# A change to a kernel

A Trainium2 kernel in raw Bass. Each change is traced through the code before it is run; then its result is given, and at the end why.

## The inputs

From the reference program:

~~~python
D_MODEL = 1024
BATCH = 1
SEQ = 256
DEPTH = 2
GRID_W = 64
N_Q_HEADS = 8
N_KV_HEADS = 2
HEAD_DIM = 64
Q_BLOCK = 128
ROPE_THETA = 10000.0
ATTN_WIDTH = N_Q_HEADS * HEAD_DIM
KV_WIDTH = N_KV_HEADS * HEAD_DIM
SGU_GROUPS = 8
SGU_WIDTH = 512
SGU_GROUP_DIM = SGU_WIDTH // SGU_GROUPS
SGU_CHUNK = 128
Q_END = ATTN_WIDTH
K_END = Q_END + KV_WIDTH
V_END = K_END + KV_WIDTH
Z_END = V_END + 2 * SGU_WIDTH
GA_END = Z_END + D_MODEL
IN_COLS = GA_END + D_MODEL
N_EXPERTS = 64
TOP_K = 8
N_GROUPS = 8
TOPK_GROUPS = 4
EXPERT_FF = 256
SHARED_FF = 256
ROUTED_SCALE = 2.5
MOE_BLOCK = 128
ALPHA = (2 * DEPTH) ** 0.25
BETA = (8 * DEPTH) ** -0.25
CTX_LEN = 256
N_MIXERS = 2
N_ATT = (DEPTH + 1) // 2
N_RWKV = DEPTH // 2
ATT_Q_HEADS = D_MODEL // HEAD_DIM
ATT_KV_HEADS = ATT_Q_HEADS // 4
ATT_GROUP = ATT_Q_HEADS // ATT_KV_HEADS
WINDOW = 128
BLOCK = 128
ROPE_BASE = 10000.0
RWKV_HEADS = D_MODEL // HEAD_DIM
DECAY_LORA = 64
ICLR_LORA = 64
GATE_LORA = 128
D_FF = 4 * D_MODEL
def setup_inputs(seed=0):
    out = dict(first_inputs(seed))
    for name, value in second_inputs(seed + 1).items():
        if name != "x":
            out[name + "_2"] = value
    return out
def setup_inputs(seed=0):
    import zlib
    import numpy as np
    out = dict(_drawn_inputs(seed))
    spreads = {}
    factors = {'q_scale': 8.0,
     'k_scale': 8.0,
     'sgu_ln_g': 8.0,
     'sgu_ln_b': 8.0,
     'b_spatial': 8.0,
     'w_branch_a': 2.785,
     'att_q_gain_2': 8.0,
     'att_k_gain_2': 8.0,
     'att_sink_2': 8.0,
     'rwkv_w1_2': 5.009,
     'rwkv_w2_2': 4.826,
     'rwkv_gn_g_2': 2.769,
     'rwkv_gn_b_2': 28.036}
    for name, (base, spread) in spreads.items():
        noise = np.random.default_rng([zlib.crc32(name.encode()), seed]).standard_normal(out[name].shape)
        drawn = base * np.exp(spread * noise) if base else spread * noise
        out[name] = jnp.asarray(drawn.astype(out[name].dtype))
    for name, factor in factors.items():
        out[name] = (out[name] * factor).astype(out[name].dtype)
    return out
~~~

## The kernel

This version passes the check below. Parts that the changes do not touch are left out, as marked.

~~~python
import math
from itertools import chain, groupby
from contextlib import ExitStack
import numpy as np
import concourse.bass as bass
from concourse import mybir
from concourse.alu_op_type import AluOpType as ALU
ACT = mybir.ActivationFunctionType
F32 = mybir.dt.float32
F32R = mybir.dt.float32r
AX = mybir.AxisListType.X
ALPHA = 4.0 ** 0.25
NRING = 5
NEXTRA = 7
NAPART = 4
NROUND = 7680
NAHEAD = 3
FORMS = {1: (128,), 2: (64, 64), 3: (64, 32, 32)}
PLAN = (2, 2, 3, 3, 3, 1, 2, 2, 3, 1, 3, 3, 3, 3, 1, 3, 2, 3, 3, 3, 3, 1, 3, 3, 2, 3)
FIRST = (16, 17, 18, 19)
NR = len(PLAN)
NQ = NR // 2
# ... lines 23 to 34 left out
ARENA = 35144
EXPM05 = math.exp(-0.5)
class Values:
    def __init__(self):
        self.known, self.counting = {}, True
    def __getitem__(self, key):
        return self.known.get(key, (None, 1)) if self.counting else self.known[key]
    def last(self, *keys):
        return max((self[k] for k in keys), key=lambda x: x[1])
class Signal:
    def __init__(self, sem, at):
        self.sem, self.at, self.n = sem, at, 0
    def __call__(self, key=None, by=1):
# ... lines 48 to 55 left out
class Banks:
    def __init__(self, tiles):
        self.tiles, self.of = tiles, {}
        self.restart()
    def restart(self):
        self.freed, self.turn, self.among = [() for _ in self.tiles], 0, range(8)
    def take(self, key, *freed):
        i = self.among[self.turn % len(self.among)]
        self.turn += 1
        return self.hold(i, key, *freed)
    def hold(self, i, key, *freed):
        old, self.freed[i], self.of[key] = self.freed[i], freed, self.tiles[i]
        return self.tiles[i], old
class Slots:
    def __init__(self, tiles, places, landed):
        self.places, self.tiles, self.landed, self.of, self.at = places, tiles, landed, {}, {}
        self.restart()
    def restart(self):
        self.used, self.turn, self.size = [() for _ in self.tiles], 0, NRING
    def take(self, key, used):
        i = self.turn % self.size
        self.turn = i + 1
        old, self.used[i], self.of[key], self.at[key] = self.used[i], used, self.tiles[i], self.places[i]
        return i, self.tiles[i], old
# ... lines 80 to 88 left out
class ScalarSteps:
    def __init__(self, e, done):
        self.e, self.done = e, done
    def act(self, out, in_, func, key=None, bias=0.0, scale=1.0, accum=None):
        more = {} if accum is None else {"accum_out": accum}
        self.e.wait_ge(*self.done.now())
        self.e.activation(out, in_, func, bias=bias, scale=scale, **more).then_inc(*self.done(key))
    def cp(self, out, in_, key=None):
        self.act(out, in_, ACT.Copy, key)
    def fma(self, out, in_, scale, bias, key=None):
        self.act(out, in_, ACT.Identity, key, bias=bias, scale=scale)
class VectorSteps:
    def __init__(self, e, done):
        self.e, self.done = e, done
    def tt(self, out, a, b, op, key=None):
        self.e.wait_ge(*self.done.now())
        self.e.tensor_tensor(out, a, b, op).then_inc(*self.done(key))
    def stt(self, out, a, s, b, op0, op1, key=None):
        self.e.wait_ge(*self.done.now())
        self.e.scalar_tensor_tensor(out, a, s, b, op0, op1).then_inc(*self.done(key))
    def ts(self, out, a, s1, s2, op0, op1, key=None):
# ... lines 110 to 112 left out
    def fma(self, out, in_, scale, bias, key=None):
        self.ts(out, in_, scale, bias, ALU.mult, ALU.add, key)
    def red(self, out, a, op, key=None):
        self.e.wait_ge(*self.done.now())
        self.e.tensor_reduce(out, a, AX, op).then_inc(*self.done(key))
    def rcp(self, out, a, key=None):
        self.e.wait_ge(*self.done.now())
        self.e.reciprocal(out, a).then_inc(*self.done(key))
    def cp(self, out, a, key=None):
        self.e.wait_ge(*self.done.now())
        self.e.tensor_copy(out, a).then_inc(*self.done(key))
    def ms(self, out, value, key=None):
        self.e.wait_ge(*self.done.now())
        self.e.memset(out, value).then_inc(*self.done(key))
    def top8(self, out, a, key=None):
        self.e.wait_ge(*self.done.now())
        self.e.max(out, a).then_inc(*self.done(key))
    def drop8(self, out, vals, a, imm, key=None):
        self.e.wait_ge(*self.done.now())
        self.e.match_replace(out, vals, a, imm).then_inc(*self.done(key))
    def bns(self, out, a, key=None):
        self.e.wait_ge(*self.done.now())
        self.e.bn_stats(out, a).then_inc(*self.done(key))
    def bna(self, out, a, key=None):
        self.e.wait_ge(*self.done.now())
        self.e.bn_aggr(out, a).then_inc(*self.done(key))
    def scan(self, out, a, b, key=None):
# ... lines 140 to 148 left out
    ins = None
    for i, (a, b) in enumerate(pairs):
        ins = pe.matmul(out, a, b, start=start and i == 0, stop=stop and i == len(pairs) - 1)
    return ins
def program(nc, D, out):
    ctx = ExitStack()
    with ctx:
        def sb(name, n):
            return ctx.enter_context(nc.sbuf_tensor(name, [128, n], F32))
        at = Values()
        signals, reached = [], {}
        def signal(name):
            signals.append(Signal(ctx.enter_context(nc.semaphore(name)), at))
            return signals[-1]
        with nc.sbuf_tensor("rounded", [128, NROUND], F32R) as rounded:
            pass
        arena = sb("arena", ARENA + NRING * 2048)
        XS = sb("XS", 2048)
        ident = sb("ident", 128)
        ones = sb("ones", 128)
        eps5 = sb("eps5", 1)
        eps6 = sb("eps6", 1)
        epsg = sb("epsg", 1)
        cond = sb("cond", 8 * 4)
        condr = sb("condr", 8 * 32)
        mod1 = sb("mod1", 2 * 32)
        mod2 = sb("mod2", 2 * 96)
# ... lines 176 to 181 stand in the diff
        flags = ctx.enter_context(nc.sbuf_tensor("flags", [128, 320], mybir.dt.int32))
        psum = Banks([ctx.enter_context(nc.psum_tensor(f"ps{i}", [128, 512], F32)) for i in range(8)])
# ... lines 184 to 187 left out
        made = signal("pe_made")
        acted = signal("act_did")
        formed = signal("dve_did")
        filled = signal("pool_did")
# ... lines 192 to 196 left out
        tiles = [arena[:, o:o + 2048] for o in place]
        weights = Slots(tiles, place, [signal(f"landed{i}") for i in range(NRING + NEXTRA)])
        VO = D["voff"]
# ... lines 200 to 202 left out
        mv2 = mod2[:, :].rearrange("p (l v k s) -> p l v k s", l=2, v=6, k=8)
        XC = gates
        X = [XS[:, :].rearrange("p (k t) -> p k t", k=8), XC[:, :].rearrange("p (k t) -> p k t", k=8)]
# ... lines 206 to 209 left out
        def vec(name, n=8):
            o = VO[name]
            return vecs[:, o:o + n]
        def keep_warm(pe, b, n):
            for _ in range(n):
                pe.matmul(b[:, 0:256], ident[:, :], condr[:, 0:256], start=True, stop=True)
# ... lines 216 to 222 left out
        def load(sp, key, used, src, parts=None, also=()):
# ... lines 224 to 230 left out
            sp.dma_start(dst, src).then_inc(*weights.landed[i](key, 16))
        def freed(pe, old):
            for key in old:
                reach(pe, *at[key])
        def reach(pe, sem, n):
            if reached.get(sem, 0) < n:
                pe.wait_ge(sem, n)
                reached[sem] = n
# ... lines 239 to 251 left out
        def partial_dve(dve, do, n):
# ... lines 253 to 256 left out
            for k in (2 * q, 2 * q + 1):
                src = w[:, k % 2 * 1024:k % 2 * 1024 + 1024]
# ... lines 259 to 277 left out
        def mods_dve(dve, do, u):
            l, v = VECTORS[u]
            dve.wait_ge(*at["mod sums", u])
            if v in (2, 5):
                dve.wait_ge(*at["gate bias", l, v])
# ... lines 283 to 306 left out
        def later_dve(dve, do, i):
            for m in range(len(LATER_AT)):
                if LATER_AT[m] == i:
# ... lines 310 to 312 left out
                    if q == 0 and w > 1:
                        dve.wait_ge(*at["later rows", w - 2])
                    for k in (2 * q, 2 * q + 1):
                        src = piece[:, k % 2 * 1024:k % 2 * 1024 + 1024]
# ... lines 317 to 322 left out
        def later_mods_pe(pe, i):
            for w in range(len(LATER)):
                if ROWS_AT[w] == i:
# ... lines 326 to 333 left out
                    ins.then_inc(*made(("later rows", w)))
# ... lines 335 to 342 left out
        def later_mods_dve(dve, do, i):
            for w in range(len(LATER)):
                if ROWS_AT[w] == i:
                    dve.wait_ge(*at["later rows", w])
# ... lines 347 to 349 left out
                if TURNS_AT[w] == i:
                    l, v = LATER[w]
                    view = psum.of["later turned", w][:, 0:256].rearrange("p (c j s r) -> p j c s r", c=2, j=4, s=2)[:, :, :, :, 0]
                    bias = vecs[:, VO[f"b2_{l}"] + v * 8:VO[f"b2_{l}"] + v * 8 + 8].rearrange("p (j c) -> p j c", c=2)
# ... lines 354 to 357 left out
        class Pump:
            def __init__(self, opens, closes=None):
                self.opens, self.closes, self.open, self.next = opens, closes, None, 0
# ... lines 361 to 377 left out
        def pe_pump(pe):
            def opens(n, blk, l, v, q):
# ... lines 380 to 387 left out
                ins.then_inc(*made(("ada rows", n)))
# ... lines 389 to 398 left out
        def dve_pump(dve):
            do = VectorSteps(dve, formed)
            def opens(n, blk, l, v, q):
                if n > 1:
                    dve.wait_ge(*at["ada turned", n - 2])
                dve.wait_ge(*at["ada rows", n])
# ... lines 405 to 419 left out
        def turned_pe(pe, l, which, ready):
# ... lines 421 to 424 left out
            if l or which:
                keep_warm(pe, psum.of["turned", l, which, 0], 7 if which else 14)
                spare, old = psum.take(("turned warm", l, which))
# ... lines 428 to 452 left out
        LN = [small[:, 16:40].rearrange("p (t s c) -> p t s c", t=2, s=2), small[:, 48:52].rearrange("p (t c) -> p t c", t=2),
# ... lines 454 to 490 left out
            def __init__(self, name, spans, q, k, v, PP, PT, RR, out, mask=None, sinks=None):
                self.name, self.spans, self.q, self.k, self.v, self.out = name, spans, q, k, v, out
                self.mask, self.sinks, self.n = mask, sinks, len(spans) // 2
                w = 256 * max(spans)
                self.P = [PP[:, i * w:i * w + w] for i in range(8)]
                self.PT = [[[p[:, (g * 2 + x) * 512:(g * 2 + x) * 512 + 512] for x in range(2)] for g in range(max(spans))]
                           for p in PT]
                self.RR = [RR[:, i * 512:i * 512 + 512] for i in range(2)]
                self.top, self.low, self.sums, self.rest = (small[:, o:o + 64] for o in (200, 264, 328, 392))
# ... lines 500 to 640 left out
        def attend_act(act, H):
            do, name = ScalarSteps(act, acted), H.name
            for i in range(H.n + 2):
                for x in range(2):
                    h = 2 * i + x
                    for t in range(2):
                        if i < H.n:
# ... lines 648 to 652 left out
                            do.act(H.weights_of(h, t), H.scores_of(h, t), ACT.Exp, (name, "p", h, t), bias=H.low[:, n:n + 1],
                                   scale=0.125, accum=H.sums[:, n:n + 1])
# ... lines 655 to 672 left out
        def ended(eng, name, *others):
            for other in others:
                eng.wait_ge(*at["end", name, other])
# ... lines 676 to 678 left out
        class MixerMemory:
            def __init__(self):
                (self.hT, self.PQ, self.PQt, self.Z, self.GS, self.qT, self.kT, self.oaT, self.obT, self.yT,
                 self.PP, self.PT, self.gain, self.tabs, self.sg, self.sbv, self.lg, self.lb, self.ws, self.TM) = carve(
                    0, 2048, 1536, 1280, 2048, 4096, 1024, 512, 1024, 1024, 2048, 8 * 256, 2 * 512, 640, 256,
                    512, 512, 1024, 1024, 1024, 1536)
                self.hv = self.hT.rearrange("p (k t) -> p k t", k=8)
                self.PQv = self.PQ.rearrange("p (t n) -> p t n", t=2)
                self.Zv = self.Z.rearrange("p (t n) -> p t n", t=2)
                self.GSv = self.GS.rearrange("p (m t) -> p m t", m=16)
                self.q4 = self.PQv[:, :, 0:640].rearrange("p t (h d) -> p t h d", h=10)
                self.t4 = self.PQt.rearrange("p (t h d) -> p t h d", t=2, h=10)
                self.tb = self.tabs.rearrange("p (c t d) -> p c t d", c=2, t=2)
                self.g3 = self.gain.rearrange("p (h d) -> p h d", h=10)
                self.qv = self.qT.rearrange("p (a t) -> p a t", a=4)
                self.kv = self.kT.rearrange("p (a t) -> p a t", a=2)
                self.oav = self.oaT.rearrange("p (a t) -> p a t", a=4)
                self.obv = self.obT.rearrange("p (c t) -> p c t", c=4)
                self.yv = self.yT.rearrange("p (c t) -> p c t", c=8)
                self.wsv = self.ws.rearrange("p (g i) -> p g i", g=8)
        M = MixerMemory()
# ... lines 700 to 717 left out
        def gate_bias(pool, l, v):
            if l:
                ended(pool, ("mixer" if v == 2 else "moe", 0), "dve")
            pool.dma_start(gate[v // 3], D["b_gate"][l][(v // 3) * 1024:(v // 3) * 1024 + 1024].partition_broadcast(128)) \
                .then_inc(*tables[f"gate_bias_{v}"](("gate bias", l, v), 16))
# ... lines 723 to 743 left out
        def mixer_pe(pe, pump, l):
# ... lines 745 to 786 left out
            for a in range(3):
                b, old = psum.take(("qkT", l, a), ("qkT out", l, a))
                freed(pe, old)
                for s in range(2):
                    for t in range(2):
                        if a < 2:
                            src = M.q4[:, t, 4 * a + 2 * s:4 * a + 2 * s + 2, :].rearrange("p h d -> p (h d)")
                        else:
                            src = M.TM[:, t * 256 + s * 128:t * 256 + s * 128 + 128]
# ... lines 796 to 872 left out
        def mixer_dve(dve, pump, l):
# ... lines 874 to 912 left out
            dve.wait_ge(*at["sgu root", l])
# ... lines 914 to 956 left out
        class ExpertMemory:
            def __init__(self):
                (self.hT, self.lg, self.lb, xe0, xe1, self.HA, self.HX, sw0, sw1, self.Gt, self.GtR, self.sc, self.sl,
                 self.mk, self.gt, self.gm, self.gs, self.sid, self.order, self.scaled) = carve(
# ... lines 961 to 966 stand in the diff
                self.mkT, self.GtT = xe1[0:64, 0:256], xe1[0:64, 256:512]
                self.keys, self.moved, self.at = xe1[0:64, 512:576], xe1[0:64, 576:640], xe1[0:64, 640:642]
# ... lines 969 to 980 left out
        E = ExpertMemory()
        ACC = 4
        def over(eng, done, l, block):
# ... lines 984 to 990 left out
            with eng.Else():
                if n:
                    eng.wait_ge(done.sem, n)
                eng.sem_inc(done.sem, done.n - n)
# ... lines 995 to 1002 left out
        def rounds(l):
            for p in range(-1, NR):
                Q = (p + 3) // 2 if p % 2 else (p + 2) // 2
                ks = (range(4) if p % 2 else range(4, 8)) if Q < NQ else ()
                yield p, p + 1 if p < NR - 1 else None, Q, ks
        def moe_pool(pool, l):
            ended(pool, ("mixer", l), "pe", "act", "dve")
            pool.dma_start(E.order, D["order"]).then_inc(*tables["order"](("order", l), 16))
            pool.dma_start(E.lg, D["ln2_g"][l].partition_broadcast(128)).then_inc(*tables["moe"](None, 16))
            pool.dma_start(E.lb, D["ln2_b"][l].partition_broadcast(128)).then_inc(*tables["moe"](("moe", l), 16))
        def expert_rows(eng, name, l, e, first=FIRST):
# ... lines 1014 to 1037 left out
        def moe_pe(pe, l):
# ... lines 1039 to 1065 left out
            pe.matmul(b[:, n:2 * n], ones[:, :], E.mk[:, o:o + n], start=False, stop=True).then_inc(*made(("first places", l)))
# ... lines 1067 to 1112 left out
            def places():
# ... lines 1114 to 1120 left out
                pe.matmul(b[:, 128:192], ones[:, :], E.mk[:, 64:128], start=False, stop=True).then_inc(*made(("places", l)))
            for p, new, Q, ks in rounds(l):
# ... lines 1123 to 1228 left out
                def add(nh):
                    reach(pe, *at["yl", l, p, nh])
                    for t in range(2):
                        for y_ in (E.YH, E.YL):
                            ins = pe.matmul(psum.tiles[ACC + t * 2 + nh][:, :], E.ST[p % 2][:, t * 128:t * 128 + 128],
# ... lines 1234 to 1239 stand in the diff
                    if ks:
                        gather(Q, ks[2 * nh], 2 + nh)
# ... lines 1242 to 1246 left out
        def moe_act(act, l):
# ... lines 1248 to 1253 left out
            act.wait_ge(*at["ln", ("mixer", l), 1])
# ... lines 1255 to 1263 left out
            def gather(Q, k):
                act.wait_ge(*at["xe", l, Q, k - k % 2])
                do.fma(E.XE[Q % 2][:, k * 256:k * 256 + 256],
                       psum.of["xe", l, Q, k - k % 2][:, k % 2 * 256:k % 2 * 256 + 256],
                       mod1[:, o + 8 + k:o + 9 + k], mod1[:, o + k:o + k + 1], ("xe out", l, Q, k))
# ... lines 1269 to 1274 stand in the diff
                        y = slice(nh * 512, nh * 512 + 512)
                        do.cp(E.YH[:, y], E.YF[:, y], ("yh", l, p, nh))
                if new is not None:
# ... lines 1278 to 1290 left out
                if new == LATE:
                    act.wait_ge(*at["flags", l])
# ... lines 1293 to 1298 stand in the diff
            for r in (2 * Q, 2 * Q + 1):
                for w, same in groupby(zip(places_of(r), columns_of(r)), lambda c: c[1][1] - c[1][0]):
# ... lines 1301 to 1308 left out
        def moe_dve(dve, l):
# ... lines 1310 to 1401 left out
            for p, new, Q, ks in rounds(l):
# ... lines 1403 to 1410 left out
                if p >= 0:
                    for nh in range(2):
                        dve.wait_ge(*at["yd", l, p, nh])
                        if p:
# ... lines 1415 to 1420 stand in the diff
                        do.tt(E.YL[:, y], E.YF[:, y], f32(E.YH[:, y]), ALU.subtract, ("yl", l, p, nh))
                if new is not None:
# ... lines 1423 to 1449 left out
            dve.wait_ge(*at["moe", l])
            for nh in range(2):
                dve.wait_ge(*at["added", l, NR - 1, nh])
                for t in range(2):
                    do.bns(LN[0][:, t, nh, :], psum.tiles[ACC + t * 2 + nh][:, :])
                    if nh:
                        ln_stats(do, ("moe", l), t)
# ... lines 1457 to 1468 stand in the diff
            freed(pe, old)
            reach(pe, *at[key, "squared", s])
            group(pe, b[:, 0:256], [(ones[:, :], sq[:, k, :]) for k in range(8)]).then_inc(*made((key, "squares", s)))
        def norm_act(act, do, key, l, which, s, sq, R, AB, dst_of, *waits):
            x = X[s]
            for w in waits:
                act.wait_ge(*w)
            do.act(sq, x, ACT.Square, (key, "squared", s))
            norm_root(act, do, key, s, R)
            norm_scale(act, do, key, l, which, s, sq, AB, dst_of)
        def norm_root(act, do, key, s, R):
            act.wait_ge(*at[key, "squares", s])
            do.act(R, psum.of[key, "squares", s][:, 0:256], ACT.Sqrt, (key, "root", s), bias=eps6[:, 0:1],
                   scale=1.0 / 1024)
        def norm_scale(act, do, key, l, which, s, sq, AB, dst_of):
            ab = AB[:, s * 8:s * 8 + 8]
            act.wait_ge(*at[key, "scaled", s])
            for k in range(1, 8, 2):
                do.fma(dst_of(s, k), sq[:, k, :], ab[:, k:k + 1], mv2[:, l, 3 * which, k, s:s + 1], (key, "normed", s, k))
        def norm_dve(dve, do, key, l, which, s, sq, R, AB, dst_of):
            norm_factor(dve, do, key, l, which, s, R, AB)
            norm_rest(dve, do, key, l, which, s, sq, R, AB, dst_of)
        def norm_factor(dve, do, key, l, which, s, R, AB):
            ab = AB[:, s * 8:s * 8 + 8]
            do.stt(ab, mv2[:, l, 3 * which + 1, :, s], 1.0, vec(f"n{which + 1}g{l}"), ALU.add, ALU.mult)
            dve.wait_ge(*at[key, "root", s])
# ... lines 1495 to 1500 left out
        def eighths_act(act, do, key, l, which, streams, m, added):
# ... lines 1502 to 1509 left out
            for k in range(1, 8, 2):
                for s in streams:
                    act.wait_ge(*at[key, "scaled", s, k // 2])
                    do.fma(m.dst_of(s, k), m.sq[s][:, k, :], m.AB[:, s * 8 + k:s * 8 + k + 1],
                           mv2[:, l, 3 * which, k, s:s + 1], (key, "normed", s, k))
        def eighths_pe(pe, key, streams, m):
            banks = []
# ... lines 1517 to 1520 left out
            for k in range(8):
                for s, b in zip(streams, banks):
                    reach(pe, *at[key, "squared", s, k])
                    ins = pe.matmul(b[:, 0:256], ones[:, :], m.sq[s][:, k, :], start=k == 0, stop=k == 7)
                    if k == 7:
                        ins.then_inc(*made((key, "squares", s)))
        def eighths_dve(dve, do, key, l, which, streams, m):
            for s in streams:
                norm_factor(dve, do, key, l, which, s, m.Rs[s], m.AB)
            for q in range(4):
                f = slice(2 * q, 2 * q + 2)
                for s in streams:
                    do.tt(m.sq[s][:, f, :], X[s][:, f, :], bc(m.Rs[s], 1, 2), ALU.mult, (key, "scaled", s, q))
                for s in streams:
                    k = 2 * q
                    do.fma(m.dst_of(s, k), m.sq[s][:, k, :], m.AB[:, s * 8 + k:s * 8 + k + 1],
                           mv2[:, l, 3 * which, k, s:s + 1], (key, "normed", s, k))
        def normed(eng, key, s):
            eng.wait_ge(*at[key, "normed", s, 6])
            eng.wait_ge(*at[key, "normed", s, 7])
# ... lines 1541 to 1550 left out
        class MlpMemory:
            def __init__(self, nseg):
# ... lines 1553 to 1559 left out
                else:
                    tokens, sq, rs, ab, x, ring, left, temps, rows, spread, diag = (
# ... lines 1562 to 1580 left out
            def dst_of(self, s, k):
                j, e = k // 2, k % 2
                part = self.raw[j // self.per][:, e, :, j % self.per, :]
                return part[:, s, :] if self.n == 256 else part
# ... lines 1585 to 1668 left out
        def rows_pe(pe, n):
# ... lines 1670 to 1680 left out
            ins.then_inc(*made(("rows", n)))
# ... lines 1682 to 1712 left out
        def mlp_act(act, l, nseg, before):
# ... lines 1714 to 1716 left out
            def squares(i):
# ... lines 1718 to 1732 left out
            if l:
                for n in range(6):
                    act.wait_ge(*at["rows", n])
# ... lines 1736 to 1783 left out
        def left_dve(dve, do, l, q):
# ... lines 1785 to 1787 left out
            dve.wait_ge(*at["squared", l, j + 1])
# ... lines 1789 to 1794 left out
        def tokens_dve(dve, do, l, nseg):
            m = MLP[l]
            for s in range(nseg):
                dve.wait_ge(*at[("mlp", l), "normed", s, 7])
# ... lines 1799 to 1816 left out
        def mlp_dve(dve, pump, l, nseg, before):
# ... lines 1818 to 1860 left out
            else:
                for t, h, c in ((0, 1, c12), (1, 0, c21)):
                    dve.wait_ge(*at["rows out", 2 + 2 * t + h])
                    do.tt(c, c, m.spread[h], ALU.mult)
                    do.tt(m.rows[t][h], c, m.rows[t][h], ALU.add, ("row", t, h))
        def rows_pool(pool):
            do, m, (c11, _, _, c22) = VectorSteps(pool, filled), MLP[1], results(1)
            pool.wait_ge(*at["rows out", 5])
# ... lines 1869 to 1872 left out
        def rows_sp(sp):
            for t, h in ((0, 0), (1, 1), (0, 1), (1, 0)):
                sp.wait_ge(*at["row", t, h])
# ... lines 1876 to 1879 left out
        class AttentionMemory:
            def first(self, h):
                return 1 - h // 16
            def __init__(self):
                (self.hT, self.PQ, self.tm, self.qT, self.kT, self.PP, self.PT, self.gain, self.tabs, own, self.mask, self.sk,
                 self.R, self.AB, self.TM) = carve(
                    0, 4096, 6144, 5120, 4096, 2048, 4096, 1024, 128, 256, 512, 512, 16, 256, 16, 2048, end=ARENA - 4096)
# ... lines 1887 to 1893 stand in the diff
                self.t4 = self.tm.rearrange("p (t h d) -> p t h d", t=4, h=20)
                self.tb = self.tabs.rearrange("p (c t d) -> p c t d", c=2, t=2)
                self.own = own.rearrange("p (m c t d) -> p m c t d", m=2, c=2, t=2)
                self.qv = v8(self.qT)
                self.kv = self.kT.rearrange("p (a t) -> p a t", a=4)
                self.ov = v8(self.oT)
                self.mk = self.mask.rearrange("p (t n) -> p t n", t=2)
# ... lines 1901 to 1906 stand in the diff
                                           B.first(h) * 256 + t * 128:B.first(h) * 256 + t * 128 + 128],
                         lambda h: B.kv[64 * (h % 2):64 * (h % 2) + 64, h % 16 // 4, B.first(h) * 256:512],
                         lambda h, c: B.PQv[:, B.first(h) * 2 + c, 1280 + 64 * (h % 16 // 4):1344 + 64 * (h % 16 // 4)],
                         B.PP, (B.tm[:, 0:2048], B.tm[:, 2048:4096]), B.PT,
                         lambda j: B.ov[:, j % 4 * 2:j % 4 * 2 + 2, B.first(4 * j) * 256:B.first(4 * j) * 256 + 256], B.mk, B.sk)
        def attention_pool(pool):
            ended(pool, ("moe", 1), "pe")
            pool.dma_start(B.gain, D["gain2"].partition_broadcast(128)).then_inc(*tables["attention"](None, 16))
# ... lines 1915 to 1920 stand in the diff
            load(sp, "ctx", ("columns", 1, 3), D["ctx"].rearrange("(t p) n -> p t n", p=128), 2)
            for i in QKV:
                load(sp, ("wqkv", i), ("qkv", i, 1), D["wqkv"][i])
            weights.size = NRING
            for _ in range(32):
# ... lines 1926 to 1945 stand in the diff
                        ins = pe.transpose(b[:, kk * 256 + t * 128:kk * 256 + t * 128 + 128], sv[:, t, k * 128:k * 128 + 128],
                                           ident[:, :])
                ins.then_inc(*made(("columns", s, k2)))
# ... lines 1949 to 1967 stand in the diff
                b, old = psum.take(("qkv", i, t), ("qkv out", i, t))
                freed(pe, old)
# ... lines 1970 to 1973 left out
                ins.then_inc(*made(("qkv", i, t)))
            for a in TURNS:
# ... lines 1976 to 1978 left out
                for t in range(4):
                    if a < 8:
                        src = B.q4[:, t, 2 * a:2 * a + 2, :].rearrange("p h d -> p (h d)")
                    else:
                        src = B.TM[:, t * 512 + (a - 8) * 128:t * 512 + (a - 8) * 128 + 128]
# ... lines 1984 to 1990 left out
            def projected(mt, s, *done):
# ... lines 1992 to 1995 left out
                c = mt % 2 * 128
# ... lines 1997 to 2002 stand in the diff
                    projected(OUT_AT.index((i, x)), 1, "context")
# ... lines 2004 to 2009 left out
        def attention_act(act):
            do = ScalarSteps(act, acted)
            act.wait_ge(*at["yf", 1, NR - 1, 1])
# ... lines 2013 to 2029 stand in the diff
                           ("qkv squares", i, t))
                do.cp(B.PQv[:, t, i * 256:i * 256 + 256], psum.of["qkv", i, t][:, 0:256], ("qkv out", i, t))
# ... lines 2032 to 2035 left out
            for a in TURNS[1::2]:
                act.wait_ge(*at["qkT 2", a])
                do.cp(B.qv[:, a, :] if a < 8 else B.kv[:, a - 8, :], psum.of["qkT 2", a][:, :], ("qkT 2 out", a))
            attend_act(act, b_heads())
            end("attention", "act", acted)
        def attention_dve(dve, pump):
# ... lines 2042 to 2054 stand in the diff
                return (w_[:, :, :, 0, :], w_[:, :, :, 1, :]) if n == 2 else (w_[:, :, 0, :], w_[:, :, 1, :])
            dve.wait_ge(*at["attention"])
            do.ts(B.sk, B.sk, -1.0, None, ALU.mult, None)
            for m in range(2):
                g = B.gain[:, 64 * m:64 * m + 64]
                do.tt(B.own[:, m, 0], B.tb[:, 0], bc(g, 1, 2), ALU.mult)
                for n in range(2):
# ... lines 2062 to 2067 stand in the diff
                ss = sums_of(i, t)
                dve.wait_ge(*at["qkv squares", i, t])
                do.red(ss, y, ALU.add, ("head sums", i, t))
                dve.wait_ge(*at["qkv out", i, t])
# ... lines 2072 to 2078 left out
                dve.wait_ge(*at["head root", i, t])
                do.rcp(ss, ss)
                do.tt(x, x, bc(ss, 2, 64), ALU.mult, ("roped 2", i, t) if i < 4 else None)
                if i == 4:
                    do.cp(B.TM[:, t * 512:t * 512 + 512].rearrange("p (g r d) -> p g r d", g=4, r=2), bc(x, 2, 2),
                          ("roped 2", 4, t))
            for a in TURNS[0::2]:
# ... lines 2086 to 2091 stand in the diff
                    dve.wait_ge(*at["attended", mt, 1])
# ... lines 2093 to 2098 stand in the diff
            end("attention", "dve", formed)
        READS = (0, 0, 256), (1, 64, 256), (1, 0, 64)
        READ_AT = 3, 1, 0
        PARTS = slice(128, 256), slice(0, 128)
        class ScanMemory:
            def __init__(self):
# ... lines 2105 to 2132 left out
            def dst_of(self, s, k):
                return self.h[:, k, :]
# ... lines 2135 to 2141 left out
        R = ScanMemory()
        class ScanBuffers:
            def __init__(self, d):
                (AR, BK, C, Ep, pc, GB, GK, GL0, GL1, Xn, Xt, Y, BN, KN, VN) = carve(
                    R.base + d * 9240, 1024, 1024, 512, 520, 16, 1024, 1024, *[512] * 8)
                self.AR, self.BK, self.GB, self.GK = (
                    a.rearrange("p (a e t) -> p a e t", a=8, e=2) for a in (AR, BK, GB, GK))
                self.GL = [v8(GL0), v8(GL1)]
                self.Xn, self.Xt, self.Y, self.C = (v8(a) for a in (Xn, Xt, Y, C))
                self.BKN, self.VU = [v8(BN), v8(KN)], [v8(VN), self.C]
                self.T, self.U1 = self.GL[0], self.Xn
                self.Ep = v8(Ep)
                self.after, self.until = (self.Ep[:, :, d:d + 64], self.Ep[:, :, 1 - d:65 - d])
                self.pc = [pc[:, i * 8:i * 8 + 8] for i in range(2)]
                c0 = d * 512
                self.mG = R.cs[:, c0:c0 + 128].rearrange("p (e t) -> p e t", e=2)
                self.level = [R.cs[:, c0 + 128 + 64 * i:c0 + 192 + 64 * i] for i in range(6)]
                self.I = R.cs[:, 1024:1088]
# ... lines 2160 to 2212 left out
        def features_pe(pe, s):
            def lora(name, src, m, n, low, nd):
# ... lines 2215 to 2219 left out
                group(pe, b[0:n, 0:256], [(w[:, k, :], src[:, k, :]) for k in range(8)]).then_inc(*made(("low " + name, s)))
# ... lines 2221 to 2250 left out
            ins.then_inc(*made(("kk sums", s)))
# ... lines 2252 to 2277 left out
        def spread_pe(pe, key, rows, ready, warm=0):
# ... lines 2279 to 2289 left out
        def spread_dve(dve, do, key, dst, done=None):
# ... lines 2291 to 2303 left out
        def features_act(act, s, before):
# ... lines 2305 to 2324 left out
            act.wait_ge(*at["kk sums", s])
# ... lines 2326 to 2365 left out
        def mix(do, s, m, dst, ks=range(8)):
# ... lines 2367 to 2962 left out
        def root_act(act, do, r):
            act.wait_ge(*at["var sums", r])
            do.act(R.var[r], banked(r, psum.of["var sums", r], 1)[:, 0, :], ACT.Sqrt, ("var root", r), bias=epsg[:, 0:1],
                   scale=1.0 / 64)
# ... lines 2967 to 3100 left out
            def root_act(self, act, do, part):
                act.wait_ge(*at["half squares", part])
                do.act(self.m.Rs[0][:, PARTS[part]], psum.of["half squares", part][:, 0:128], ACT.Sqrt, ("half root", part),
                       bias=eps6[:, 0:1], scale=1.0 / 1024)
# ... lines 3105 to 3294 left out
        weights.fresh = None
        for engine in (sync, tensor, scalar, vector, pool):
            engine(rehearsal)
        at.counting = False
# ... lines 3299 to 3321 left out
    I = {k: np.asarray(v) for k, v in I.items()}
# ... lines 3323 to 3383 left out
    bias = 63.0 - np.arange(64)
    bias[list(FIRST)] = 2.0 ** 20 * (len(FIRST) - np.arange(len(FIRST)))
# ... lines 3386 to 3391 left out
    row, col = (t // 64 - 2).astype(np.float32), (t % 64 - 32).astype(np.float32)
# ... lines 3393 to 3465 left out
~~~

## The check

Each version is built for the chip and then run in the instruction-level simulator with its race detector on. The run must end, and the outputs must be finite and agree with the reference within bounds. A version can fail by a data race, a semaphore race, a deadlock, NaN or inf, wrong values, a read of memory that it has not written, or a refusal by the build. The simulator fills memory that was never written with NaN and refuses most reads of bytes that still belong to an earlier tile.

## Change 1, to the kernel above

~~~diff
--- before.py
+++ after.py
@@ -176,6 +176,7 @@
         vecs = sb("vecs", D["vecs"].shape[1])
         stage = sb("stage", 2 * 256)
         halves = sb("halves", 64)
+        norms = sb("norms", 24)
         small = sb("small", 512)
         routing = sb("routing", 832)
         gates = sb("gates", 2 * 1024)
@@ -961,6 +962,8 @@
                     NROUND, 2048, 1024, 1024, 2048, 2048, 1024, 1024, 512, 512, 130, 130, 128, 128, 128, 256, 16, 128, 128,
                     353, 128, end=ARENA - NEXTRA * 2048)
                 self.YF = arena[:, 5120:6144]
+                o = NROUND + 2048 + 1024 + 1024 + 2048 + 2048
+                self.last = arena[:, o:o + 2048]
                 self.rank_at, self.key_row, self.caps, self.iota = (
                     self.order[:, i:j] for i, j in ((0, 64), (64, 128), (128, 192), (192, 320)))
                 self.key_col, self.index = self.order[:, 320:321], self.order[:, 321:353]
@@ -1234,6 +1237,8 @@
                                             y_[:, nh * 512:nh * 512 + 512], start=p == 0 and y_ is E.YH,
                                             stop=p == NR - 1 and y_ is E.YL)
                     ins.then_inc(*made(("added", l, p, nh)))
+                if l and p == NR - 1:
+                    SCALED[1].columns_pe(pe, range(4))
                 if p >= 0:
                     add(0)
                 for nh in range(2):
@@ -1269,6 +1274,10 @@
             for k in (0, 1, 4, 5):
                 gather(0, k)
             for p, new, Q, ks in rounds(l):
+                if l and p == NR - 1:
+                    act.wait_ge(*at["ctx"])
+                    SCALED[1].root_act(act, do)
+                    SCALED[1].diagonal_act(act, do)
                 if p >= 0:
                     for nh in range(2):
                         act.wait_ge(*at["yf", l, p, nh])
@@ -1293,6 +1302,8 @@
                     over(act, over_act, l, block)
                 for k in ks[0:2]:
                     gather(Q, k)
+            if l:
+                SCALED[1].normed_act(act, do, range(8))
             ln_act(act, do, ("moe", l))
             end(("moe", l), "act", acted)
         def alike(Q):
@@ -1415,6 +1426,8 @@
                             dve.wait_ge(*at["added", l, p - 1, nh])
                         do.stt(E.YF[:, nh * 512:nh * 512 + 512], psum.of["yd", l, p, nh][:, :], E.ws[p % 2], gate[1][:, nh * 512:nh * 512 + 512],
                                ALU.mult, ALU.mult, ("yf", l, p, nh))
+                        if l and p == NR - 1 and nh == 0:
+                            SCALED[1].factors_dve(dve, do)
                     for nh in range(2):
                         y = slice(nh * 512, nh * 512 + 512)
                         dve.wait_ge(*at["yh", l, p, nh])
@@ -1457,12 +1470,12 @@
             for t in range(2):
                 for nh in range(2):
                     f = slice(nh * 512, nh * 512 + 512)
-                    do.stt(E.hT[:, t * 1024 + nh * 512:t * 1024 + nh * 512 + 512], psum.tiles[ACC + t * 2 + nh][:, :],
+                    do.stt(E.last[:, t * 1024 + nh * 512:t * 1024 + nh * 512 + 512], psum.tiles[ACC + t * 2 + nh][:, :],
                            LN[1][:, t, 0:1], E.lg[:, f], ALU.subtract, ALU.mult, ("sum out", l, t * 2 + nh))
                 dve.wait_ge(*at["ln root", ("moe", l), t])
                 do.rcp(LN[2][:, t:t + 1], LN[2][:, t:t + 1])
                 f = slice(t * 1024, t * 1024 + 1024)
-                do.stt(XS[:, f], E.hT[:, f], LN[2][:, t:t + 1], E.lb, ALU.mult, ALU.add, ("ln", ("moe", l), t))
+                do.stt(XS[:, f], E.last[:, f], LN[2][:, t:t + 1], E.lb, ALU.mult, ALU.add, ("ln", ("moe", l), t))
             end(("moe", l), "dve", formed)
         def norm_pe(pe, key, s, sq, *waits):
             b, old = psum.take((key, "squares", s), (key, "root", s))
@@ -1887,7 +1900,7 @@
                 self.oT, = carve(ARENA - 4096, 4096)
                 self.sq = [v8(self.PP[:, s * 2048:s * 2048 + 2048]) for s in range(2)]
                 self.Rs = self.R, self.R
-                self.xT = self.qT[:, 0:2048]
+                self.xT = self.hT[:, 0:2048]
                 self.hv = v8(self.hT)
                 self.PQv = self.PQ.rearrange("p (t n) -> p t n", t=4)
                 self.q4 = self.PQv[:, :, 0:1280].rearrange("p t (h d) -> p t h d", h=20)
@@ -1901,6 +1914,46 @@
             def dst_of(self, s, k):
                 return self.hv[:, k, s * 256:s * 256 + 256]
         B = AttentionMemory()
+        class ScaledColumns:
+            def __init__(self, s):
+                self.s, self.AB, self.r = s, norms[:, s * 8:s * 8 + 8], norms[:, 16 + 2 * s:18 + 2 * s]
+                self.spare, self.diag = B.qT[:, 2560:3584], B.qT[:, s * 256:s * 256 + 256]
+            def rows(self, t):
+                rows = weights.of["ctx"] if self.s else XS
+                return rows[:, t * 1024:t * 1024 + 1024]
+            def root_act(self, act, do):
+                for t in range(2):
+                    do.act(self.spare, self.rows(t), ACT.Square, accum=self.r[:, t:t + 1])
+                do.act(self.r, self.r, ACT.Sqrt, ("row root", self.s), bias=eps6[:, 0:1], scale=1.0 / 1024)
+            def factors_dve(self, dve, do):
+                do.stt(self.AB, mv2[:, 0, 1, :, self.s], 1.0, vec("n1g0"), ALU.add, ALU.mult)
+                dve.wait_ge(*at["row root", self.s])
+                do.rcp(self.r, self.r, ("row factor", self.s))
+            def diagonal_act(self, act, do):
+                act.wait_ge(*at["row factor", self.s])
+                for t in range(2):
+                    do.act(self.diag[:, t * 128:t * 128 + 128], ident[:, :], ACT.Copy, ("diagonal", self.s) if t else None,
+                           scale=self.r[:, t:t + 1])
+            def columns_pe(self, pe, banks=None):
+                for k2 in range(4):
+                    key, out_ = ("scaled columns", self.s, k2), [("qkv", "normed", self.s, 2 * k2 + kk) for kk in range(2)]
+                    b, old = psum.take(key, *out_) if banks is None else psum.hold(banks[k2], key, *out_)
+                    freed(pe, old)
+                    reach(pe, *at["diagonal", self.s])
+                    for kk in range(2):
+                        for t in range(2):
+                            k = 2 * k2 + kk
+                            ins = pe.matmul(b[:, kk * 256 + t * 128:kk * 256 + t * 128 + 128],
+                                            self.rows(t)[:, k * 128:k * 128 + 128], self.diag[:, t * 128:t * 128 + 128],
+                                            start=True, stop=True)
+                    ins.then_inc(*made(key))
+            def normed_by(self, eng, do, ks):
+                for k in ks:
+                    eng.wait_ge(*at["scaled columns", self.s, k // 2])
+                    do.fma(B.dst_of(self.s, k), psum.of["scaled columns", self.s, k // 2][:, k % 2 * 256:k % 2 * 256 + 256],
+                           self.AB[:, k:k + 1], mv2[:, 0, 0, k, self.s:self.s + 1], ("qkv", "normed", self.s, k))
+            normed_act = normed_dve = normed_by
+        SCALED = [ScaledColumns(s) for s in range(2)]
         def b_heads():
             return Heads("att", [1] * 16 + [2] * 16,
                          lambda h, t: B.qv[64 * (h % 2):64 * (h % 2) + 64, h % 16 // 2,
@@ -1915,6 +1968,8 @@
             pool.dma_start(B.tabs, D["rope2"]).then_inc(*tables["attention"](None, 16))
             pool.dma_start(B.mask, D["mask"]).then_inc(*tables["attention"](None, 16))
             pool.dma_start(B.sk, D["sink"].partition_broadcast(128)).then_inc(*tables["attention"]("attention", 16))
+            pool.wait_ge(*at["columns out", 0, 3])
+            VectorSteps(pool, filled).cp(XS[:, :], B.xT, "x turned")
         def attention_sp(sp, pump):
             pump.until(1, 0, 0, 1, 2)
             weights.size = 7
@@ -1926,20 +1981,19 @@
                 pump()
             for i in range(4):
                 load(sp, ("w_o", i), ("attended", 2 * i + 1, 0), D["w_o"][i])
-        QKV = (4, 5, 0, 1, 2, 3)
+        QKV = (0, 1, 2, 3, 4, 5)
         BLOCKS = [(i, t) for i in QKV for t in (2, 3)] + [(i, t) for t in (0, 1) for i in QKV]
-        TURNS = (8, 9, 10, 11, 0, 1, 2, 3, 4, 5, 6, 7)
+        TURNS = (0, 1, 2, 3, 4, 5, 6, 7, 8, 9, 10, 11)
+        ROOT_BY, DIAGONAL_BY, COLUMNS_BY = (1, 2), (1, 3), (3, 2)
+        TURNED_AT = [(i, x) for i in range(2) for x in range(2)]
         def sums_of(i, t):
             o = 64 + t * 20 + i * 4
             return small[:, o:o + 4]
-        def turning_pe(pe, s, src, warm=0):
+        def turning_pe(pe, s, src, k2s=range(4)):
             sv = src.rearrange("p (t n) -> p t n", t=2)
-            for k2 in range(4):
+            for k2 in k2s:
                 b, old = psum.take(("columns", s, k2), ("columns out", s, k2))
                 freed(pe, old)
-                if k2 == 0 and warm:
-                    keep_warm(pe, b, warm)
-                    reach(pe, *at["ln", ("moe", 1), 1])
                 for kk in range(2):
                     for t in range(2):
                         k = 2 * k2 + kk
@@ -1949,19 +2003,11 @@
         def attention_pe(pe, pump):
             reach(pe, *at["ctx"])
             turning_pe(pe, 1, weights.of["ctx"])
-            b, old = psum.take(("qkv", "squares", 1), ("qkv", "root", 1))
-            freed(pe, old)
-            keep_warm(pe, b, 5)
-            for k in range(8):
-                reach(pe, *at["qkv", "squared", 1, k // 2])
-                ins = pe.matmul(b[:, 0:256], ones[:, :], B.sq[1][:, k, :], start=k == 0, stop=k == 7)
-            ins.then_inc(*made(("qkv", "squares", 1)))
-            turning_pe(pe, 0, XS[:, :], 12)
             pump.until(1, 0, 0, 1, 2)
             for i, t in BLOCKS:
-                if (i, t) == (5, 2):
-                    norm_pe(pe, "qkv", 0, B.sq[0])
-                if (i, t) == (4, 0):
+                if (i, t) == COLUMNS_BY:
+                    SCALED[0].columns_pe(pe)
+                if (i, t) == (0, 0):
                     normed(pe, "qkv", 0)
                 w = weights.of["wqkv", i].rearrange("p (k c) -> p k c", k=8)
                 reach(pe, *at["wqkv", i])
@@ -1997,6 +2043,8 @@
                 group(pe, b[:, 0:256], [(w[:, k, c:c + 128], B.ov[:, k, s * 256:s * 256 + 256]) for k in range(8)]) \
                     .then_inc(*made(("attended", mt, s)))
             def context_out(i, x):
+                if (i, x) in TURNED_AT:
+                    turning_pe(pe, 0, XS[:, :], [TURNED_AT.index((i, x))])
                 if (i, x) in OUT_AT:
                     for j in range(4):
                         reach(pe, *at["att", "o out", j])
@@ -2013,17 +2061,14 @@
             for k2 in range(4):
                 act.wait_ge(*at["columns", 1, k2])
                 do.cp(XC[:, k2 * 512:k2 * 512 + 512], psum.of["columns", 1, k2][:, :], ("columns out", 1, k2))
-                do.act(B.sq[1][:, 2 * k2:2 * k2 + 2, :], X[1][:, 2 * k2:2 * k2 + 2, :], ACT.Square, ("qkv", "squared", 1, k2))
-            norm_root(act, do, "qkv", 1, B.R)
-            for k in range(1, 8, 2):
-                act.wait_ge(*at["qkv", "scaled", 1, k // 2])
-                do.fma(B.dst_of(1, k), B.sq[1][:, k, :], B.AB[:, 8 + k:9 + k], mv2[:, 0, 0, k, 1:2], ("qkv", "normed", 1, k))
-            ended(act, ("moe", 1), "dve")
-            for k2 in (1, 3):
-                act.wait_ge(*at["columns", 0, k2])
-                do.cp(B.xT[:, k2 * 512:k2 * 512 + 512], psum.of["columns", 0, k2][:, :], ("columns out", 0, k2))
-            norm_act(act, do, "qkv", 0, 0, 0, B.sq[0], B.R, B.AB, B.dst_of, at["x turned"])
             for i, t in BLOCKS:
+                if (i, t) == ROOT_BY:
+                    ended(act, ("moe", 1), "dve")
+                    SCALED[0].root_act(act, do)
+                if (i, t) == DIAGONAL_BY:
+                    SCALED[0].diagonal_act(act, do)
+                if (i, t) == COLUMNS_BY:
+                    SCALED[0].normed_act(act, do, (2, 3, 6, 7))
                 act.wait_ge(*at["qkv", i, t])
                 if i != 5:
                     do.act(B.tm[:, t * 1280 + i * 256:t * 1280 + i * 256 + 256], psum.of["qkv", i, t][:, 0:256], ACT.Square,
@@ -2042,13 +2087,6 @@
             do = VectorSteps(dve, formed)
             ended(dve, ("moe", 1), "pe", "act")
             pump.until(1, 0, 0, 1, 2)
-            eighths_dve(dve, do, "qkv", 0, 0, [1], B)
-            for k2 in (0, 2):
-                dve.wait_ge(*at["columns", 0, k2])
-                do.cp(B.xT[:, k2 * 512:k2 * 512 + 512], psum.of["columns", 0, k2][:, :], ("columns out", 0, k2))
-            dve.wait_ge(*at["columns out", 0, 3])
-            do.cp(XS[:, :], B.xT, "x turned")
-            norm_dve(dve, do, "qkv", 0, 0, 0, B.sq[0], B.R, B.AB, B.dst_of)
             def halves(v):
                 n = len(v.shape) - 1
                 w_ = v.rearrange("p h (g e j) -> p h g e j", g=2, e=2) if n == 2 else v.rearrange("p (g e j) -> p g e j", g=2, e=2)
@@ -2062,6 +2100,10 @@
                     for t in range(2):
                         do.tt(halves(B.own[:, m, 1, t])[n], halves(B.tb[:, 1, t])[n], halves(g)[1 - n], ALU.mult)
             for i, t in BLOCKS:
+                if (i, t) == ROOT_BY:
+                    SCALED[0].factors_dve(dve, do)
+                if (i, t) == COLUMNS_BY:
+                    SCALED[0].normed_dve(dve, do, (0, 1, 4, 5))
                 if i == 5:
                     continue
                 x, y, m = B.q4[:, t, 4 * i:4 * i + 4, :], B.t4[:, t, 4 * i:4 * i + 4, :], i // 4
@@ -2086,6 +2128,10 @@
                 dve.wait_ge(*at["qkT 2", a])
                 do.cp(B.qv[:, a, :] if a < 8 else B.kv[:, a - 8, :], psum.of["qkT 2", a][:, :], ("qkT 2 out", a))
             def context_added(i, x):
+                if (i, x) in TURNED_AT:
+                    k2 = TURNED_AT.index((i, x))
+                    dve.wait_ge(*at["columns", 0, k2])
+                    do.cp(B.xT[:, k2 * 512:k2 * 512 + 512], psum.of["columns", 0, k2][:, :], ("columns out", 0, k2))
                 if (i, x) in OUT_AT:
                     mt = OUT_AT.index((i, x))
                     x = X[1][:, mt, :]
@@ -2093,6 +2139,7 @@
                     do.stt(x, psum.of["attended", mt, 1][:, 0:256], mv2[:, 0, 2, mt, 1:2], x, ALU.mult, ALU.add,
                            ("attention added", mt, "context"))
             attend_dve(dve, pump, b_heads(), context_added)
+            dve.wait_ge(*at["x turned"])
             for mt in range(8):
                 dve.wait_ge(*at["attended", mt, 0])
                 add_gated(do, 0, 0, mt, psum.of["attended", mt, 0], 1, ("attention added", mt))
~~~

### Trace

1. Hunks in order.
- `norms = sb("norms", 24)` is a new SBUF tensor.
- `E.last` is a new view, `arena[:, 15872:17920]`.
- `moe_pe` gains `SCALED[1].columns_pe(pe, range(4))` at `l=1, p=25`, on banks 0 to 3.
- `moe_act` gains a wait on `ctx`, then `root_act` and `diagonal_act`, and after the rounds `normed_act` for k 0 to 7.
- `moe_dve` gains `factors_dve` after `yf` nh=0, and its LN tail writes `E.last` instead of `E.hT`.
- `B.xT` moves from `qT` to `hT`.
- Class `ScaledColumns` is added.
- Pool gains the `x turned` copy.
- The QKV and TURNS orders change. The turning of XS moves into the `context_out` and `context_added` hooks.
- The squares and norm blocks of both streams are removed, and a DVE wait on `x turned` is added.

2. Address map. Experts start at 7680:
- hT 7680-9728, lg to 10752, lb to 11776
- xe0 to 13824, xe1 to 15872
- HA to 16896, HX to 17920
- sw0 and sw1 to 18944.

`o = 7680+2048+1024+1024+2048+2048 = 15872`, so `last` is exactly HA plus HX. Attention:
- hT 0-4096, PQ 4096-10240, tm 10240-15360, qT 15360-19456.
- Diagonal 0 is 15360-15616 and diagonal 1 is 15616-15872 (both in xe1).
- The spare is 17920-18944 (sw0, sw1).

Neither the diagonals nor the spare overlaps `last`.

3. Does the DVE tail overwrite HA or HX too early? The tail follows `dve.wait_ge(*at["added", l, NR - 1, nh])`. The Trainium skill's tensor engine page says that matmuls complete in program order, so earlier PE reads of HA and HX are over. This closes for PE.

4. Arithmetic. `matmul(out, rows[:, k*128...], diag)` gives `rows.T @ diag`, that is x[token, feature] times r[token], already turned. `r` is sqrt(sum/1024 + eps) and then its reciprocal. `AB` is (1+scale)*gain, and the `fma` adds the shift. This matches the removed norm. The operands are fp32 SBUF to PSUM, 256 columns per k and 512 per bank. Legal.

5. Round 25 across engines.
- ACT waits `ctx`, signals `row root`, then waits `row factor`.
- DVE does `yf` nh=0 after `yd` nh=0, and `factors_dve` waits `row root`.
- PE waits `diagonal`, then runs `add(0)`.
- Nothing ACT waits for there needs a later PE instruction, unless the `ctx` slot does. SP issues `ctx` behind `pump.until`, and the earlier PE code also reached `ctx` before its own pump.

The last owner of the slot lies in omitted lines. No cycle appears in what is printed.

6. Is the modulation ready? `factors_dve` reads `mv2[:, 0, 1, :, 1]` inside `moe_dve`, ahead of the DVE `pump.until(1, 0, 0, 1, 2)`. If that call still had work, these columns would be unwritten or stale. `moe_*` takes no pump, while the mixers do. Whether the mixers finish v 0 and 1 is in omitted lines. This stays an open risk.

7. Does the spare at 17920 race with a reader? ACT writes it at p=25 after the added wait on `at["ctx"]`. sw0 was last used for round 25, at p=24, and sw1 for round 23, at p=22. The reader and its order are omitted, as is the slot wait of `ctx` on SP. Nothing printed proves a race. The same holds for diagonal 1 in xe1, although `row factor` there brings ACT behind DVE's `yf` nh=0 and thus behind `yd`.

8. `normed_act` writes arena 0-4096, the rounded area, after `scaled columns`. PE issued those columns in the last trip, where `new` is None and no gather remains, so earlier matmuls are complete. YF at 5120 is outside. If ST or YH lay below 4096, `add` could still read them; that layout is omitted.

9. Banks. `hold(banks[k2], key, *out_)` records the two `normed` keys, and `freed(pe, old)` waits for the previous owner. `turning_pe(pe, 1, ...)` afterwards inherits those keys. No ACT read of banks 0 to 3 is left open by a printed line.

10. Removed wait: ACT's `ended(..., "dve")` now stands at `(1, 2)`. What do (0,2) and (0,3) write in the arena before it? tm 12800-13056 and 14080-14336; PQ 7168-7424 and 8704-8960. The DVE tail may still be reading lg and lb (9728-11776), `last` and banks 4 to 7. No overlap: 8704 lies in E.hT, which the tail has left. The move of `last` closes this.

11. Stream 0 split: ACT does k 2,3,6,7 and DVE does 0,1,4,5. `normed` waits only keys 6 and 7, both ACT now, so does PE read DVE's columns unordered at (0,0)? The columns take banks c to c+3. Blocks (3,2) to (5,3) take six banks: c+4 to c+7, c, c+1. Block (0,0) takes c+2, whose freed keys are `normed` 0,4 and 0,5. It waits on both before its matmuls, and DVE's counter covers k 0 and 1 as well. With a rotation over four banks the waits come sooner. The order holds through the bank.

12. XS at `(1, 2)`: ACT has waited for the end of DVE's moe part. PE reaches `diagonal` behind that, then reads XS. The spare and diagonal 0 lie in qT, which is written only after PE's later turns. Closed.

13. `xT` in hT: DVE copies after `columns, 0, k2`, which PE issues in the attention hooks behind every QKV matmul, so hT is dead. Pool waits `columns out, 0, 3`, the last of four DVE copies, and PE's reads of XS are behind it. Pool touches SBUF only. DVE waits `x turned` before `add_gated`. That the hooks are called for (0,0) to (1,1) is not printed; the hook signature is unchanged.

14. TURNS now starts with the q heads. `roped 2` keys come from DVE's BLOCKS loop, which runs wholly before its TURNS loop, so each wait points to earlier work.

15. Weighing. The printed lines show regions fitted edge to edge and waits that cover every visible new access. The riskiest is the read of DVE's normed columns at (0,0), closed by `freed(pe, old)` on bank c+2. What could still break is a race on the spare at 17920, or modulation columns read before the pump, both resting on omitted lines. The forecast is a pass with moderate confidence.

Verdict before the run: it passes the check (chance of passing: 66 in 100).

### Result

The version passed the check.

## Why change 1 passed

A near version failed with a data race:

~~~text
PsumBankConflict: PSUM bank conflict (core 0): DVE READ(ps2) and the earlier Activation READ(ps2) both use PSUM bank 2, partitions 0-31, and nothing orders them: the earlier instruction is Activation instruction #438 and engine DVE is only synchronized with Activation instructions through #437.
Prior Instruction I-38288 : ACT Activation wait:S[act_did]>=437 out=[dt.float32@arena_set+512:[[45384, 128], [1, 256]]] in=[dt.float32@ps2_set+256:[[512, 128], [1, 256]], dt.float32@mod2_set+2:[[192, 128], [1, 1]], dt.float32@norms_set+1:[[24, 128], [1, 1]], 0] func=ActivationFunctionType.Identity  update:S[act_did]++1
[cut]
~~~

From that version to this one:

~~~diff
--- before.py
+++ after.py
@@ -2069,5 +2069,5 @@
                     SCALED[0].diagonal_act(act, do)
                 if (i, t) == COLUMNS_BY:
-                    SCALED[0].normed_act(act, do, range(1, 8, 2))
+                    SCALED[0].normed_act(act, do, (2, 3, 6, 7))
                 act.wait_ge(*at["qkv", i, t])
                 if i != 5:
@@ -2104,5 +2104,5 @@
                     SCALED[0].factors_dve(dve, do)
                 if (i, t) == COLUMNS_BY:
-                    SCALED[0].normed_dve(dve, do, range(0, 8, 2))
+                    SCALED[0].normed_dve(dve, do, (0, 1, 4, 5))
                 if i == 5:
                     continue
~~~

The easiest place to break was the split of `SCALED[0]`'s columns between two engines at `COLUMNS_BY`. `columns_pe` puts features `2*k2` and `2*k2+1` into one bank, 256 columns each. ACT now takes `(2, 3, 6, 7)`, which is the whole banks of k2 = 1 and 3. DVE takes `(0, 1, 4, 5)`, the banks of k2 = 0 and 2. No bank is read by both.

The near version used `range(1, 8, 2)` on ACT and `range(0, 8, 2)` on DVE, so every one of the four banks had two readers. Each engine waits only on PE's `("scaled columns", ...)`, which orders neither reader against the other. The message shows ACT reading `ps2_set+256` with `norms_set+1` and `mod2_set+2`, writing `arena_set+512`: feature k = 1, in the upper half of bank 2. The DVE operand is cut, but it is likely the read of k = 0 in the same bank. Disjoint columns do not help.

The deciding rule is in the message and in the Trainium skill's PSUM page: two engines must be ordered per bank and quadrant, read against read included. On `SCALED[1]` the question does not arise, since ACT alone runs `normed_act(act, do, range(8))`.

The trace in hindsight. The forecast was right, but the trace never tested the risk that decides the case. Step 11 recorded the split "ACT does k 2,3,6,7 and DVE does 0,1,4,5" and asked only whether PE reads DVE's output in order; it did not ask whether both engines read one bank. Its own fact, "512 per bank" in step 4, was enough to see it. Steps 5, 6, 7, 8 and 13 leaned on left-out lines: the slot of `ctx`, the modulation columns, the readers at 17920, the place of ST and YH, and the hook calls. The clean run found no race, hang or unwritten read there in the simulator; no run on a chip is shown.

To carry over. When the evacuation of PSUM banks is split between ScalarE and VectorE, map each index to its bank and quadrant and check that no quadrant of a bank has both engines as unordered readers, even at disjoint columns.
